# A change to a kernel

A Trainium2 kernel in Tile for eight cores. Each change is traced through the code before it is run; then its result is given, and at the end why.

## The inputs

From the reference program:

~~~python
D_MODEL = 1024
BATCH = 1
SEQ = 256
DEPTH = 1
CHUNK = 64
Q_BLOCK = 128
EPS = 1e-6
N_HEADS = 16
N_KV_HEADS = 4
HEAD_DIM = 64
ROPE_DIM = HEAD_DIM // 4
ROPE_THETA = 500000.0
IDX_HEADS = 8
IDX_DIM = 64
TOPK_MAX = 256
SSD_D_INNER = 2 * D_MODEL
SSD_HEAD_DIM = 64
SSD_HEADS = SSD_D_INNER // SSD_HEAD_DIM
SSD_GROUPS = 4
SSD_STATE = 128
SSD_CONV = 4
SSD_XBC = SSD_D_INNER + 2 * SSD_GROUPS * SSD_STATE
N_EXPERT_GROUPS = 4
EXPERTS_PER_GROUP = 8
EXPERT_TOPK = 2
EXPERT_HIDDEN = 256
Q_W = N_HEADS * HEAD_DIM
KV_W = N_KV_HEADS * HEAD_DIM
IQ_W = IDX_HEADS * IDX_DIM
SPLITS = (Q_W, KV_W, KV_W, IQ_W, IDX_DIM, IDX_HEADS, SSD_D_INNER, SSD_XBC, SSD_HEADS, D_MODEL, D_MODEL)
IN_PROJ_W = sum(SPLITS)
kernel_name = "hybrid_dsa_ssd_hiermoe_block"
~~~

The reference program's inputs, by name, type and shape, before any split over the cores:

~~~text
x: bfloat16 [1, 256, 1024]
attn_norm: bfloat16 [1, 1024]
w_in: bfloat16 [1, 1024, 9320]
q_norm: bfloat16 [1, 64]
k_norm: bfloat16 [1, 64]
idx_k_norm: bfloat16 [1, 64]
conv_w: bfloat16 [1, 4, 3072]
conv_b: bfloat16 [1, 3072]
dt_bias: bfloat16 [1, 32]
a_log: bfloat16 [1, 32]
d_skip: bfloat16 [1, 32]
ssd_norm: bfloat16 [1, 2048]
w_attn_branch: bfloat16 [1, 1024, 1024]
w_ssd_branch: bfloat16 [1, 2048, 1024]
w_out: bfloat16 [1, 1024, 1024]
ffn_norm: bfloat16 [1, 1024]
w_route_group: bfloat16 [1, 1024, 4]
b_route_group: bfloat16 [1, 4]
w_route_expert: bfloat16 [1, 1024, 32]
b_route_expert: bfloat16 [1, 32]
w_gate: bfloat16 [1, 4, 8, 1024, 256]
w_up: bfloat16 [1, 4, 8, 1024, 256]
w_down: bfloat16 [1, 4, 8, 256, 1024]
~~~

## The kernel

This version passes the check below. Parts that the changes do not touch are left out, as marked.

~~~python
import numpy as np
import concourse.bass as bass
from concourse import mybir
from concourse.kernels.custom_comms import mesh
F32 = mybir.dt.float32
BF = mybir.dt.bfloat16
ACT = mybir.ActivationFunctionType
ALU = mybir.AluOpType
AX = mybir.AxisListType
G = [list(range(8))]
C8 = ("core_a", "core_b", "hbm")
NEG = -1.0e30
EPS = 1e-6
def input_shard_spec():
    return {
        "w_attn_branch": (None, C8, None),
        "w_ssd_branch": (None, C8, None),
        "w_gate": (None, ("core_a", "core_b"), "hbm", None, None),
        "w_up": (None, ("core_a", "core_b"), "hbm", None, None),
        "w_down": (None, ("core_a", "core_b"), "hbm", None, None),
    }
def _tables():
    half = 8
    inv = np.float32(500000.0) ** (-np.arange(half, dtype=np.float32) * np.float32(2.0) / np.float32(16))
    ang = np.arange(256, dtype=np.float32)[:, None] * inv[None, :].astype(np.float32)
    c, s = np.cos(ang.astype(np.float64)), np.sin(ang.astype(np.float64))
    perm = np.zeros((128, 128))
    for b in (0, 64):
        for d in range(8):
            perm[b + d, b + 8 + d] = 1; perm[b + 8 + d, b + d] = 1
    cos2, sin2 = np.ones((128, 256)), np.zeros((128, 256))
    for b in (0, 64):
        for d in range(8):
            cos2[b + d] = c[:, d]; cos2[b + 8 + d] = c[:, d]
            sin2[b + d] = -s[:, d]; sin2[b + 8 + d] = s[:, d]
    i = np.arange(128)
    ident = np.eye(128)
    tri = (i[:, None] <= i[None, :]) * 1.0
    negm = np.where(i[None, :] < i[:, None], NEG, 0.0)
    blk = ((i[:, None] // 64) == (i[None, :] // 64)) / 64.0
    sel3 = np.zeros((128, 4, 128))
    for h in range(4):
        for j in range(3):
            sel3[32 * j + h, h, :] = 1
    u0 = np.concatenate([tri, np.ones((128, 128))], 1)
    c16 = np.zeros((128, 2, 16)); s16 = np.zeros((128, 2, 16))
    for t in range(2):
        c16[:, t, 0:8] = c[t * 128:(t + 1) * 128]; c16[:, t, 8:16] = c16[:, t, 0:8]
        s16[:, t, 0:8] = -s[t * 128:(t + 1) * 128]; s16[:, t, 8:16] = s[t * 128:(t + 1) * 128]
    slt = np.zeros((128, 64))
    for t in range(2):
        slt[i, t * 32 + t * 16 + i % 16] = 1
    sel = ((i[:, None] % 32) == np.arange(32)[None, :]) * 1.0
    mske = (np.arange(8)[None, :] == 2 * (i[:, None] // 32)) * 1.0
    msko = (np.arange(8)[None, :] == 2 * (i[:, None] // 32) + 1) * 1.0
    pair = ((i[:, None] // 32) == (i[None, :] // 32)) & ((i[:, None] % 16) == (i[None, :] % 16))
    tab = np.concatenate([ident, perm, c16.reshape(128, 32), s16.reshape(128, 32), u0, sel, mske, msko], 1).astype(np.float32)
    tabb = np.concatenate([ident, negm, negm, sel3.reshape(128, 512), slt], 1)
    r = np.arange(256)
    adm = np.where((r[None, :] // 64) <= (r[:, None] // 64), 0.0, NEG).astype(np.float32)
    own = np.arange(8)[:, None, None] * 16 + np.arange(2)[None, :, None] * 128 + np.arange(16)[None, None, :]
    own = own.reshape(8, 32)
    cs4 = np.stack([np.tile(cos_[:, own], (1, 1, 4)) for cos_ in (cos2, sin2)], 2)
    adm8 = adm[own.reshape(-1)]
    sown = np.zeros((128, 8, 2, 128))
    for r in range(8):
        for p in range(128):
            tok = own[r, p % 32]
            sown[tok % 128, r, tok // 128, p] = 1
    cs4 = np.concatenate([cs4, sown], 2)
    return tab, adm8, cs4.reshape(128, 4096).astype(np.float32), tabb, pair.astype(np.float32)
def kernel(tc, ins, outs):
    nc = tc.nc
    V, S, P, T, Q = nc.vector, nc.scalar, nc.gpsimd, nc.tensor, nc.sync
    out = outs[0][0]
    import ml_dtypes
    tab_np, adm_np, cs_np, tabb_np, pair_np = _tables()
    tab_d = nc.inline_tensor(tab_np, name="k_tab")
    adm_d = nc.inline_tensor(adm_np, name="k_adm")
    cs_d = nc.inline_tensor(cs_np, name="k_cs")
    pair_d = nc.inline_tensor(pair_np, name="k_pair")
    tabb_d = nc.inline_tensor(tabb_np.astype(ml_dtypes.bfloat16), name="k_tabb")
    pid = Q.partition_id()
    grp = pid // 2
    pidp = P.partition_id()
    pidv = V.partition_id()
    grpp = pidp // 2
    with tc.sbuf_pool(name="sb", bufs=1) as sb, tc.sbuf_pool(name="sp_", bufs=12) as sp_, tc.sbuf_pool(name="lp_", bufs=4) as lp_, tc.psum_pool(name="pp", bufs=8) as pp:
        def st(name, shape, dt=F32, tag=None):
            return sb.tile(shape, dt, name=name, tag=tag or name)
        def tm(name, shape, dt=F32):
            n = int(np.prod(shape[1:])) * (4 if dt == F32 else 2)
            assert n <= 2048
            return (lp_ if n > 1024 else sp_).tile(shape, dt, name=name, tag="x")
        def ps(name, dt=F32):
            return pp.tile([128, 512 if dt == F32 else 1024], dt, name=name, tag="b")
# ... lines 97 to 99 left out
        for t in range(2):
            Q.dma_start(out=xt[:, t, :], in_=x[t * 128:(t + 1) * 128, :])
        tabb = st("tabb", [128, tabb_np.shape[1]], BF)
        gAb = st("gAb", [128, 8], BF)
        S.dma_start(out=gAb[:], in_=ins["attn_norm"][0].rearrange("(k p) -> p k", p=128))
        S.dma_start(out=tabb[:, 0:128], in_=tabb_d[:, 0:128])
        wi = ins["w_in"][0].rearrange("(k p) n -> p k n", p=128)
        def wload(name, off, n, tag=None):
            w = st(name, [128, 8, n], BF, tag=tag)
            Q.dma_start(out=w[:], in_=wi[:, :, bass.ds(off, n)])
            return w
        gB1 = st("gB1", [128, 3, 64], BF)
        S.dma_start(out=gB1[:, 0, :], in_=ins["idx_k_norm"][:, :].to_broadcast([128, 64]))
        wA = st("wA", [128, 8, 848], BF, tag="wA")
        w_i = wA
        Q.dma_start(out=wA[:, :, 512:584], in_=wi[:, :, 2048:2120])
        Q.dma_start(out=wA[:, :, 584:588], in_=wi[:, :, bass.ds(pid * 4 + 7240, 4)])
        Q.dma_start(out=wA[:, :, 0:512], in_=wi[:, :, 1536:2048])
        tab = st("tab", [128, tab_np.shape[1]])
        Q.dma_start(out=tab[:], in_=tab_d[:, :])
        w_B = wload("w_B", grp * 128 + 6216, 128)
        w_C = wload("w_C", grp * 128 + 6728, 128)
        Q.dma_start(out=wA[:, :, 588:716], in_=wi[:, :, bass.ds(pid * 128, 128)])
        Q.dma_start(out=wA[:, :, 716:780], in_=wi[:, :, bass.ds(grp * 64 + 1024, 64)])
        Q.dma_start(out=wA[:, :, 780:844], in_=wi[:, :, bass.ds(grp * 64 + 1280, 64)])
        cs4 = st("cs4", [128, 4, 128])
        P.dma_start(out=cs4[:].rearrange("p a n -> p (a n)"), in_=cs_d[:, bass.ds(pidp * 512, 512)])
        rw = st("rw", [5, 512], BF)
        cw = ins["conv_w"][0]
        cb = ins["conv_b"]
        P.dma_start(out=rw[0:4, 256:512].rearrange("j (a c) -> j a c", a=2), in_=cw[:, 2048:3072].rearrange("j (a c) -> j a c", a=2)[:, :, bass.ds(grpp * 128, 128)])
        P.dma_start(out=rw[4:5, 256:512].rearrange("j (a c) -> j a c", a=2), in_=cb[:, 2048:3072].rearrange("j (a c) -> j a c", a=2)[:, :, bass.ds(grpp * 128, 128)])
        P.dma_start(out=rw[0:4, 0:256], in_=cw[:, bass.ds(pidp * 256, 256)])
        P.dma_start(out=rw[4:5, 0:256], in_=cb[:, bass.ds(pidp * 256, 256)])
        hv = st("hv", [128, 3, 4], BF)
        for j, nm in enumerate(["dt_bias", "a_log", "d_skip"]):
            P.dma_start(out=hv[:, j, :], in_=ins[nm][:, bass.ds(pidp * 4, 4)].to_broadcast([128, 4]))
        adm = st("adm", [32, 256])
        P.dma_start(out=adm[:], in_=adm_d[bass.ds(pidp * 32, 32), :])
        vec = st("vec", [10, 128], BF)
        P.dma_start(out=vec[8:10, :], in_=ins["ssd_norm"][0, bass.ds(pidp * 256, 256)].rearrange("(j p) -> j p", p=128))
        xo = st("xo", [32, 1024], BF, tag="xo")
        P.dma_start(out=xo[:], in_=x.rearrange("(t r) n -> t r n", t=2)[:, bass.ds(pidp * 16, 16), :])
        Q.dma_start(out=vec[0:8, :], in_=ins["ffn_norm"][0].rearrange("(k p) -> k p", p=128))
        Q.dma_start(out=gB1[:, 1, :], in_=ins["q_norm"][:, :].to_broadcast([128, 64]))
        Q.dma_start(out=gB1[:, 2, :], in_=ins["k_norm"][:, :].to_broadcast([128, 64]))
        w_x = wload("w_x", pid * 256 + 4168, 256)
        Q.dma_start(out=tabb[:, 128:960], in_=tabb_d[:, 128:960])
        w_z = wload("w_z", pid * 256 + 2120, 256)
        w_g = st("w_g", [128, 8, 2, 128], BF)
        Q.dma_start(out=w_g[:, :, 0, :], in_=wi[:, :, bass.ds(pid * 128 + 7272, 128)])
        Q.dma_start(out=w_g[:, :, 1, :], in_=wi[:, :, bass.ds(pid * 128 + 8296, 128)])
        wa = st("wa", [128, 1024], BF)
        Q.dma_start(out=wa[:], in_=ins["w_attn_branch"][0])
        ws = st("ws", [128, 2, 1024], BF)
        Q.dma_start(out=ws[:], in_=ins["w_ssd_branch"][0].rearrange("(i p) n -> p i n", p=128))
        pair = st("pair", [128, 128])
        Q.dma_start(out=pair[:], in_=pair_d[:, :])
        wo = st("wo", [128, 8, 1024], BF)
        wov = ins["w_out"][0].rearrange("(k p) n -> p k n", p=128)
        for k in range(4):
            Q.dma_start(out=wo[:, 2 * k:2 * k + 2, :], in_=wov[:, 2 * k:2 * k + 2, :])
        rb = st("rb", [32, 36], BF)
        wrb = st("wrb", [128, 8, 36], BF)
        wdA = st("wdA", [128, 4, 2, 1024], BF, tag="wA")
        wd = [wdA[:, e] for e in range(4)]
        wgu = st("wgu", [128, 4, 2, 8, 256], BF)
        wg = [wgu[:, e, 0] for e in range(4)]
        wu = [wgu[:, e, 1] for e in range(4)]
        def loads0():
            V.memset(wgu[:, :, :, 0, 0:1], 0.0)
            V.memset(wdA[:, 0:2, 0, 0:1], 0.0)
            Q.dma_start(out=rb[:, 0:4], in_=ins["b_route_group"][:, :].to_broadcast([32, 4]))
            Q.dma_start(out=rb[:, 4:36], in_=ins["b_route_expert"][:, :].to_broadcast([32, 32]))
            Q.dma_start(out=wrb[:, :, 0:4], in_=ins["w_route_group"][0].rearrange("(k p) n -> p k n", p=128))
            Q.dma_start(out=wrb[:, :, 4:36], in_=ins["w_route_expert"][0].rearrange("(k p) n -> p k n", p=128))
            for e in range(4):
                for w, nm in ((wg[e], "w_gate"), (wu[e], "w_up")):
                    Q.dma_start(out=w, in_=ins[nm][0, 0, e].rearrange("(k p) n -> p k n", p=128))
            load_d(0)
            load_d(1)
        def load_d(e):
            Q.dma_start(out=wd[e], in_=ins["w_down"][0, 0, e].rearrange("(k p) n -> p k n", p=128))
        def loads1():
            P.memset(wdA[:, 2:4, 0, 0:1], 0.0)
            load_d(2)
            load_d(3)
        def last_trigger():
            return next(i for i in reversed(nc.cur_bb.bb.instructions) if "RemoteDMABroadcast" in type(i).__name__)
        o = 0
        def tb(n):
            nonlocal o
            a = tab[:, o:o + n]; o += n
            return a
        ident, perm, c16, s16, u0, sel, mske, msko = [tb(n) for n in (128, 128, 32, 32, 256, 32, 8, 8)]
        tri = u0[:, 0:128]
        identb, neg2 = tabb[:, 0:128], tabb[:, 128:384]
        sel3 = tabb[0:96, 384:896]
        slt = tabb[:, 896:960]
        ones = st("ones", [128, 128])
        V.memset(ones[:], 1.0)
        onesb = st("onesb", [128, 128], BF)
# ... lines 202 to 205 left out
        V.memset(eps[:], EPS)
        def rpow(o_, i_, shape_ap):
            P.tensor_tensor(o_, i_, shape_ap, ALU.pow)
        ET = mybir.EngineType
        def projT(name, lhs):
            p_ = ps(name)
            for k in range(8):
                for hl in range(2):
                    T.matmul(p_[:, 0:256], lhsT=lhs(k), rhs=xhl[:, k, hl, :], start=(k == 0 and hl == 0), stop=(k == 7 and hl == 1))
            return p_
        def projN(p_, t, n, w):
            for k in range(8):
                for hl in range(2):
                    T.matmul(p_[:, 0:n], lhsT=xhl[:, k, hl, t * 128:(t + 1) * 128], rhs=w(k), start=(k == 0 and hl == 0), stop=(k == 7 and hl == 1))
        gA = st("gA", [128, 8])
        xhl = st("xhl", [128, 8, 2, 256], BF)
# ... lines 222 to 227 left out
        RS = st("RS", [128, 256])
        cc = c16.rearrange("p (t d) -> p t d", t=2)
        sn = s16.rearrange("p (t d) -> p t d", t=2)
        with tc.manual_schedule(engines={ET.PE, ET.Activation, ET.DVE}):
# ... lines 232 to 327 left out
            acc = {}
            def cv0(i, p_):
                if p_ is None:
                    V.tensor_tensor(xc[:, i, 3:259], xc[:, i, 3:259], RS[:], ALU.mult)
                else:
                    V.tensor_tensor(xc[:, i, 3:259], p_[:, 0:256], RS[:], ALU.mult)
                acc[i] = tm(f"acc{i}", [128, 256])
                S.activation(acc[i][:], xc[:, i, 0:256], ACT.Identity, scale=vvc[:, i, 0:1], bias=vvc[:, i, 4:5])
            def cvj(i, j):
                V.scalar_tensor_tensor(acc[i][:], xc[:, i, j:j + 256], vvc[:, i, j:j + 1], acc[i][:], op0=ALU.mult, op1=ALU.add)
            def cvt(i):
                th = tm(f"th{i}", [128, 256])
                S.activation(th[:], acc[i][:], ACT.Tanh, scale=0.5)
                return th
            def cvs(i, th):
                V.scalar_tensor_tensor(sc[:, i, :], th[:], 1.0, acc[i][:], op0=ALU.add, op1=ALU.mult)
            dtv = st("dtv", [128, 2, 4])
# ... lines 345 to 360 left out
            pC = ps("xp")
            def cproj(ks):
                for k in ks:
                    for hl in range(2):
                        T.matmul(pC[:, 0:256], lhsT=w_C[:, k, :], rhs=xhl[:, k, hl, :], start=(k == 0 and hl == 0), stop=(k == 7 and hl == 1))
# ... lines 366 to 377 left out
            nac = st("nac", [128, 2, 4])
            def rnd(n=1):
                for _ in range(n):
                    V.max(m8[:], wk[:])
                    V.match_replace(wk[:], m8[:], wk[:], -3.0e38)
# ... lines 383 to 408 left out
            A = st("A", [128, 2, 3, 64], tag="A")
            VP = st("VP", [128, 2, 2, 128])
# ... lines 411 to 439 left out
            MB = st("MB", [128, 2, 256], BF)
# ... lines 441 to 470 left out
        with tc.manual_schedule(engines={ET.PE}):
# ... lines 472 to 547 left out
            GT = st("GT", [128, 2, 8, 32])
            def gate(a):
                gz = tm(f"gz{a}", [128, 256])
                V.tensor_tensor(gz[:], gpp[:, 0:256], RS[:], ALU.mult)
                S.activation(gsx[:, a].rearrange("p s (t q) -> p t s q", t=2), gz[:].rearrange("p (t s q) -> p t s q", t=2, s=8), ACT.Tanh, scale=0.5)
                mesh.tile_mesh_alltoall_device(tc, GT[:, a], gsx[:, a], "R p S f -> S p R f", replica_groups=G, stream=f"g{a}")
# ... lines 554 to 559 left out
                pt = ps("pt")
# ... lines 561 to 570 left out
            ysq = st("ysq", [128, 2, 256], tag="rel")
            def ypart(i):
                yp = ps("yp")
                for h2 in range(2):
# ... lines 575 to 594 left out
        PR = st("PR", [128, 2, 2, 2, 2, 512], BF, tag="big")
# ... lines 596 to 604 left out
        MG = st("MG", [128, 8, 2, 32], BF)
        mm = st("mm", [128, 8, 32])
        x1 = st("x1", [128, 8, 32])
        h16 = st("h16", [128, 8, 32], BF)
        HT = st("HT", [128, 2, 8, 128], BF, tag="xo4")
        sq1 = tm("sq1", [128, 8, 32])
        hg = tm("hg", [128, 8, 32])
        def partial(b, hf, lhs, w, n, mid=None):
            for t in range(2):
                pp_ = ps("pp_")
                for j in range(n):
                    for hl in range(2):
                        T.matmul(pp_[:], lhsT=lhs(j, hl)[:, t * 128:(t + 1) * 128], rhs=w(j)[:, hf * 512:(hf + 1) * 512], start=(j == 0 and hl == 0), stop=(j == n - 1 and hl == 1))
                d_ = pw[b][hf][:, t]
                S.activation(d_[:, 0, :], pp_[:], ACT.Copy)
                V.tensor_tensor(d_[:, 1, :], pp_[:], d_[:, 0, :], ALU.subtract)
                if t == 0 and mid is not None:
                    mid()
            mesh.tile_mesh_alltoall_device(tc, PR[:, b, hf].rearrange("p t a n -> p (t a n)"), pw[b][hf][:].rearrange("p t a n -> p (t a n)"), "R (S q) f -> S (R q) f", replica_groups=G, stream=f"p{b}{hf}")
        def core_sum(b, hf):
            mp_ = ps("mp_")
            for d in range(4):
                for t in range(2):
                    terms = [(0, sS[:, t, 0, :]), (1, sS[:, t, 0, :]), (0, sS[:, t, 1, :])] if b else [(0, sel16), (1, sel16)]
                    for n, (hl, r_) in enumerate(terms):
                        T.matmul(mp_[:, d * 32 + t * 16:d * 32 + t * 16 + 16], lhsT=PR[:, b, hf, t, hl, d * 128:(d + 1) * 128], rhs=r_, start=n == 0, stop=n == len(terms) - 1)
            dd = slice(hf * 4, hf * 4 + 4)
            mv = mp_[:, 0:128].rearrange("p (d q) -> p d q", d=4)
            V.scalar_tensor_tensor((mm if b else m1)[:, dd, :], GT[:, b, dd, :], 1.0, mv, op0=ALU.add, op1=ALU.mult)
            if b:
                V.tensor_tensor(mm[:, dd, :], mm[:, dd, :], m1[:, dd, :], ALU.add)
                S.activation(MG[:, dd, 0, :], mm[:, dd, :], ACT.Copy)
                V.tensor_tensor(MG[:, dd, 1, :], mm[:, dd, :], MG[:, dd, 0, :], ALU.subtract)
        def warm(n):
            wp = ps("wp")
            for k in range(n):
                T.matmul(wp[:, 0:256], lhsT=xhl[:, 0, 0, 0:128], rhs=xhl[:, 0, 0, :], start=k == 0, stop=k == n - 1)
        with tc.manual_schedule(engines={ET.PE, ET.Activation, ET.DVE}):
            ypart(1)
            fa = (lambda j, hl: yA[:, hl, :], lambda j: wa, 1)
            fs_ = (lambda j, hl: yS[:, j, hl, :], lambda j: ws[:, j, :], 2)
            partial(0, 0, *fa)
            partial(0, 1, *fa)
            sspp = ps("sspp")
            for t in range(2):
                for i in range(2):
                    T.matmul(sspp[:, t:t + 1], lhsT=ysq[:, i, t * 128:(t + 1) * 128], rhs=ones[:, 0:1], start=i == 0, stop=i == 1)
            V.tensor_copy(sso[:], sspp[:, 0:2])
            mesh.tile_mesh_alltoall_device(tc, SSo[:], sso[:], "R (S q) f -> S (R q) f", replica_groups=G, stream="q")
            partial(1, 0, *fs_)
            gate(0)
            rkp = ps("rkp")
            def rkm():
                T.matmul(rkp[:, 0:2], lhsT=pair[:], rhs=SSo[:], start=True, stop=True)
                V.tensor_scalar(rk[:], rkp[:, 0:2], 1.0 / 512, 4 * EPS, op0=ALU.mult, op1=ALU.add)
                rpow(rk[:], rk[:], mhalf[:, 0:2])
            partial(1, 1, *fs_, mid=rkm)
            for t in range(2):
                V.tensor_scalar(sS[:, t, 0, :], sel16, rk[:, t:t + 1], None, op0=ALU.mult)
            for t in range(2):
                V.scalar_tensor_tensor(sS[:, t, 1, :], sel16, rk[:, t:t + 1], sS[:, t, 0, :], op0=ALU.mult, op1=ALU.subtract)
            gpp = projT("gpp", lambda k: w_g[:, k, 1, :])
            gate(1)
            with tc.issue_after(last_trigger()):
                loads1()
            S.activation(wrf[:], wrb[:], ACT.Copy)
            core_sum(0, 0)
            core_sum(0, 1)
            warm(8)
# ... lines 674 to 677 left out
            for rh in range(2):
                for dh in range(2):
                    for d in range(4):
                        for R in range(4 * rh, 4 * rh + 4):
                            T.matmul(xps[dh][:, d * 64:(d + 1) * 64], lhsT=wo[:, R, (4 * dh + d) * 128:(4 * dh + d + 1) * 128], rhs=MG[:, R].rearrange("p a q -> p (a q)"), start=(R == 0 and d == 0), stop=(R == 7 and d == 3))
            for dh in range(2):
                dd = slice(4 * dh, 4 * dh + 4)
                xv = xps[dh][:, 0:256].rearrange("p (d a q) -> p d a q", d=4, a=2)
                V.scalar_tensor_tensor(x1[:, dd, :], xv[:, :, 0, :], 0.5, xoT[:, dd, :], op0=ALU.mult, op1=ALU.add)
                V.scalar_tensor_tensor(x1[:, dd, :], xv[:, :, 1, :], 0.5, x1[:, dd, :], op0=ALU.mult, op1=ALU.add)
                V.tensor_tensor(h16[:, dd, :], x1[:, dd, :], gF[:, dd].unsqueeze(2).to_broadcast([128, 4, 32]), ALU.mult)
                mesh.tile_mesh_allgather_device(tc, HT[:, dh], h16[:, dd, :].rearrange("p d q -> p (d q)"), "R p f -> S p R f", replica_groups=G, stream=f"h{dh}")
                S.activation(sq1[:, dd, :], x1[:, dd, :], ACT.Square)
            V.tensor_tensor(hg[:], x1[:], gF.unsqueeze(2).to_broadcast([128, 8, 32]), ALU.mult)
            warm(12)
            np_ = ps("np_")
            for d in range(8):
                T.matmul(np_[0:32, 0:1], lhsT=sq1[:, d, :], rhs=ones[:, 0:1], start=d == 0, stop=d == 7)
            r1 = st("r1", [32, 1])
            V.tensor_scalar(r1[:], np_[0:32, 0:1], 1.0 / 1024, EPS, op0=ALU.mult, op1=ALU.add)
            rpow(r1[:], r1[:], mhalf[0:32, 0:1])
            rp = ps("rp")
            for d in range(8):
                T.matmul(rp[0:32, 0:36], lhsT=hg[:, d, :], rhs=wrf[:, d, :], start=d == 0, stop=d == 7)
            rd = st("rd", [32, 32])
            V.tensor_scalar(rd[:], ident[0:32, 0:32], r1[:], None, op0=ALU.mult)
            rpb = ps("rpb")
            T.matmul(rpb[:, 0:32], lhsT=ones[0:32, :], rhs=rd[:], start=True, stop=True)
            r1f = st("r1f", [128, 32])
            V.tensor_copy(r1f[:], rpb[:, 0:32])
        R1 = st("R1", [128, 8, 32], tag="RS")
        mesh.tile_mesh_allgather_device(tc, R1[:], r1f[:], "R p f -> S p R f", replica_groups=G, stream="r")
        lg = st("lg", [32, 36])
        V.scalar_tensor_tensor(lg[:], rp[0:32, 0:36], r1[:], rb[:], op0=ALU.mult, op1=ALU.add)
        gm = st("gm", [32, 4])
        V.reduce_max(gm[:, 0:1], lg[:, 0:4], axis=AX.X)
        V.tensor_scalar(gm[:, 1:2], gm[:, 0:1], -1.0, None, op0=ALU.mult)
        ge = st("ge", [32, 4])
        S.activation(ge[:], lg[:, 0:4], ACT.Exp, bias=gm[:, 1:2], accum_out=gm[:, 2:3])
        goh = st("goh", [32, 4])
        V.tensor_scalar(goh[:], lg[:, 0:4], gm[:, 0:1], NEG, op0=ALU.is_lt, op1=ALU.mult)
        el = st("el", [32, 32])
        V.tensor_tensor(el[:].rearrange("p (g e) -> p g e", g=4), lg[:, 4:36].rearrange("p (g e) -> p g e", g=4), goh[:].unsqueeze(2).to_broadcast([32, 4, 8]), ALU.add)
        t8 = st("t8", [32, 8])
        V.max(t8[:], el[:])
        nv = st("nv", [32, 4])
        V.tensor_scalar(nv[:, 0:1], t8[:, 0:1], -1.0, None, op0=ALU.mult)
        S.activation(nv[:, 1:2], t8[:, 1:2], ACT.Exp, bias=nv[:, 0:1])
        V.tensor_scalar(nv[:, 1:2], nv[:, 1:2], 1.0, gm[:, 2:3], op0=ALU.add, op1=ALU.mult)
        V.reciprocal(nv[:, 2:3], nv[:, 1:2])
        V.tensor_scalar(nv[:, 2:3], nv[:, 2:3], 0.5, None, op0=ALU.mult)
        ex = st("ex", [32, 32])
        S.activation(ex[:], el[:], ACT.Exp, bias=nv[:, 0:1])
        cm = st("cm", [32, 32])
        V.scalar_tensor_tensor(cm[:], el[:], t8[:, 1:2], ex[:], op0=ALU.is_ge, op1=ALU.mult)
        V.tensor_scalar(cm[:], cm[:], nv[:, 2:3], r1[:], op0=ALU.mult, op1=ALU.mult)
        cd = st("cd", [32, 32, 32], BF)
        V.tensor_tensor(cd[:], cm[:].unsqueeze(2).to_broadcast([32, 32, 32]), ident[0:32, 0:32].unsqueeze(1).to_broadcast([32, 32, 32]), ALU.mult)
        cbs = st("cbs", [128, 8, 128], BF, tag="w_B")
        cdf = cd[:].rearrange("p a b -> p (a b)")
        def bcast_c():
          for i in range(2):
            cp = ps("cp")
            T.matmul(cp[:], lhsT=onesb[0:32, :], rhs=cdf[:, i * 512:(i + 1) * 512], start=True, stop=True)
            S.activation(cbs[:].rearrange("p s f -> p (s f)")[:, i * 512:(i + 1) * 512], cp[:], ACT.Copy)
        CB = st("CB", [128, 8, 4, 32], BF, tag="w_C")
        gu = {}
        last = []
        dn = [[ps("dn") for _ in range(2)] for _ in range(2)]
        with tc.manual_schedule(engines={ET.PE}):
            for e in range(5):
                if e < 4:
                    for f in range(2):
                        fs = slice(f * 128, (f + 1) * 128)
                        pr = []
                        for w in (wg[e], wu[e]):
                            ap_ = ps("ap_")
                            for k in range(8):
                                T.matmul(ap_[:, 0:256], lhsT=w[:, k, fs], rhs=HT[:, k // 4, :, (k % 4) * 32:(k % 4 + 1) * 32], start=k == 0, stop=k == 7)
                            pr.append(ap_)
                        ap_, up_ = pr
                        th = tm(f"eth{e}{f}", [128, 256])
                        gg = tm(f"eg{e}{f}", [128, 256])
                        V.tensor_tensor(gg[:], ap_[:, 0:256], R1[:].rearrange("p r q -> p (r q)"), ALU.mult)
                        S.activation(th[:], gg[:], ACT.Tanh, scale=0.5)
                        V.scalar_tensor_tensor(th[:], th[:], 1.0, gg[:], op0=ALU.add, op1=ALU.mult)
                        V.tensor_tensor(th[:], th[:], up_[:, 0:256], ALU.mult)
                        gu[e, f] = th
                if e == 0:
                    bcast_c()
                    mesh.tile_mesh_alltoall_device(tc, CB[:].rearrange("p r e q -> p r (e q)"), cbs[:], "R p S f -> S p R f", replica_groups=G)
                if e == 0:
                    continue
                for f in range(2):
                    th = gu[e - 1, f]
                    a = st(f"act{e - 1}{f}", [128, 256], BF)
                    P.tensor_tensor(a[:].rearrange("p (t r q) -> p r t q", t=2, r=8), th[:].rearrange("p (r t q) -> p r t q", r=8, t=2), CB[:, :, e - 1, :].rearrange("p r (t q) -> p r t q", t=2), ALU.mult)
                    if e < 4:
                        for hf in range(2):
                            for t in range(2):
                                T.matmul(dn[t][hf][:], lhsT=a[:, t * 128:(t + 1) * 128], rhs=wd[e - 1][:, f, hf * 512:(hf + 1) * 512], start=(e == 1 and f == 0), stop=False)
                    last = last[-1:] + [a]
                if e == 4:
                    for hf in range(2):
                        for t in range(2):
                            for f in range(2):
                                T.matmul(dn[t][hf][:], lhsT=last[f][:, t * 128:(t + 1) * 128], rhs=wd[3][:, f, hf * 512:(hf + 1) * 512], start=False, stop=f == 1)
            po = [st("po0", [128, 2, 512], BF, tag="xc"), st("po1", [128, 2, 512], BF, tag="w_x")]
            PO = [st("PO0", [128, 2, 512], BF, tag="w_z"), st("PO1", [128, 2, 512], BF, tag="xt")]
            for hf in range(2):
                S.activation(po[hf][:, 0, :], dn[0][hf][:], ACT.Copy)
                V.tensor_copy(po[hf][:, 1, :], dn[1][hf][:])
                mesh.tile_mesh_alltoall_device(tc, PO[hf][:].rearrange("p t n -> p (t n)"), po[hf][:].rearrange("p t n -> p (t n)"), "R (S q) f -> S (R q) f", replica_groups=G, stream=f"o{hf}")
            fo = st("fo", [32, 1024], BF)
            fps = []
            for hf in range(2):
                fp = ps("fp")
                for d in range(4):
                    T.matmul(fp[0:32, d * 128:(d + 1) * 128], lhsT=x1[:, hf * 4 + d, :], rhs=ident, start=d == 0, stop=False)
                fps.append(fp)
            FO = st("FO", [32, 2, 8, 512], BF, tag="big")
            ov = out.rearrange("(t r q) n -> t q r n", t=2, r=8)
            for hf in range(2):
                fp = fps[hf]
                for t in range(2):
                    T.matmul(fp[0:32, :], lhsT=slt[:, t * 32:(t + 1) * 32], rhs=PO[hf][:, t, :], start=False, stop=t == 1)
                hs = slice(hf * 512, (hf + 1) * 512)
                if hf:
                    S.activation(fo[:, hs], fp[0:32, :], ACT.Copy)
                else:
                    V.tensor_copy(fo[:, hs], fp[0:32, :])
                mesh.tile_mesh_allgather_device(tc, FO[:, hf], fo[:, hs], "R p f -> S p R f", replica_groups=G, stream=f"f{hf}")
                for t in range(2):
                    Q.dma_start(out=ov[t][:, :, hs], in_=FO[t * 16:(t + 1) * 16, hf])
~~~

## The check

Each version is built for the chip and then run in the instruction-level simulator with its race detector on. The run must end, and the outputs must be finite and agree with the reference within bounds. A version can fail by a data race, a semaphore race, a deadlock, NaN or inf, wrong values, a read of memory that it has not written, or a refusal by the build. The simulator fills memory that was never written with NaN and refuses most reads of bytes that still belong to an earlier tile. Tile gives a tile its slot at its first write; tiles of one tag take their slots in the order in which the code first writes them, while other ready work may be reordered; a deadlock over slots is found when the kernel is built.

## Change 1, to the kernel above

~~~diff
--- before.py
+++ after.py
@@ -11,6 +11,7 @@
 C8 = ("core_a", "core_b", "hbm")
 NEG = -1.0e30
 EPS = 1e-6
+CAP = 80
 def input_shard_spec():
     return {
         "w_attn_branch": (None, C8, None),
@@ -68,16 +69,17 @@
             tok = own[r, p % 32]
             sown[tok % 128, r, tok // 128, p] = 1
     cs4 = np.concatenate([cs4, sown], 2)
-    return tab, adm8, cs4.reshape(128, 4096).astype(np.float32), tabb, pair.astype(np.float32)
+    return tab, adm8, cs4.reshape(128, 4096).astype(np.float32), tabb, pair.astype(np.float32), np.tile(np.arange(1, 257), (128, 1))
 def kernel(tc, ins, outs):
     nc = tc.nc
     V, S, P, T, Q = nc.vector, nc.scalar, nc.gpsimd, nc.tensor, nc.sync
     out = outs[0][0]
     import ml_dtypes
-    tab_np, adm_np, cs_np, tabb_np, pair_np = _tables()
+    tab_np, adm_np, cs_np, tabb_np, pair_np, iota_np = _tables()
     tab_d = nc.inline_tensor(tab_np, name="k_tab")
     adm_d = nc.inline_tensor(adm_np, name="k_adm")
     cs_d = nc.inline_tensor(cs_np, name="k_cs")
+    iota_d = nc.inline_tensor(iota_np.astype(ml_dtypes.bfloat16), name="k_iota")
     pair_d = nc.inline_tensor(pair_np, name="k_pair")
     tabb_d = nc.inline_tensor(tabb_np.astype(ml_dtypes.bfloat16), name="k_tabb")
     pid = Q.partition_id()
@@ -155,6 +157,8 @@
         Q.dma_start(out=ws[:], in_=ins["w_ssd_branch"][0].rearrange("(i p) n -> p i n", p=128))
         pair = st("pair", [128, 128])
         Q.dma_start(out=pair[:], in_=pair_d[:, :])
+        iob = st("iob", [128, 256], BF)
+        Q.dma_start(out=iob[:], in_=iota_d[:, :])
         wo = st("wo", [128, 8, 1024], BF)
         wov = ins["w_out"][0].rearrange("(k p) n -> p k n", p=128)
         for k in range(4):
@@ -658,7 +662,8 @@
                 T.matmul(rkp[:, 0:2], lhsT=pair[:], rhs=SSo[:], start=True, stop=True)
                 V.tensor_scalar(rk[:], rkp[:, 0:2], 1.0 / 512, 4 * EPS, op0=ALU.mult, op1=ALU.add)
                 rpow(rk[:], rk[:], mhalf[:, 0:2])
-            partial(1, 1, *fs_, mid=rkm)
+            partial(1, 1, *fs_)
+            rkm()
             for t in range(2):
                 V.tensor_scalar(sS[:, t, 0, :], sel16, rk[:, t:t + 1], None, op0=ALU.mult)
             for t in range(2):
@@ -690,6 +695,9 @@
                 S.activation(sq1[:, dd, :], x1[:, dd, :], ACT.Square)
             V.tensor_tensor(hg[:], x1[:], gF.unsqueeze(2).to_broadcast([128, 8, 32]), ALU.mult)
             warm(12)
+            htp = ps("htp", BF)
+            for d in range(8):
+                T.transpose(htp[0:32, d * 128:(d + 1) * 128], h16[:, d, :], identb)
             np_ = ps("np_")
             for d in range(8):
                 T.matmul(np_[0:32, 0:1], lhsT=sq1[:, d, :], rhs=ones[:, 0:1], start=d == 0, stop=d == 7)
@@ -705,8 +713,14 @@
             T.matmul(rpb[:, 0:32], lhsT=ones[0:32, :], rhs=rd[:], start=True, stop=True)
             r1f = st("r1f", [128, 32])
             V.tensor_copy(r1f[:], rpb[:, 0:32])
+            htk = st("htk", [32, 1024], BF)
+            S.activation(htk[:], htp[0:32, :], ACT.Copy, scale=r1[:])
         R1 = st("R1", [128, 8, 32], tag="RS")
         mesh.tile_mesh_allgather_device(tc, R1[:], r1f[:], "R p f -> S p R f", replica_groups=G, stream="r")
+        HTK = st("HTK", [128, 2, 1024], BF, tag="w_g")
+        mesh.tile_mesh_allgather_device(tc, HTK[:], htk[:], "R (t p) k -> S (R p) t k", sizes={"t": 2}, replica_groups=G, stream="t")
+        yov = st("yov", [128, 2, 1024], tag="xhl")
+        P.memset(yov[:], 0.0)
         lg = st("lg", [32, 36])
         V.scalar_tensor_tensor(lg[:], rp[0:32, 0:36], r1[:], rb[:], op0=ALU.mult, op1=ALU.add)
         gm = st("gm", [32, 4])
@@ -720,6 +734,10 @@
         V.tensor_tensor(el[:].rearrange("p (g e) -> p g e", g=4), lg[:, 4:36].rearrange("p (g e) -> p g e", g=4), goh[:].unsqueeze(2).to_broadcast([32, 4, 8]), ALU.add)
         t8 = st("t8", [32, 8])
         V.max(t8[:], el[:])
+        sm = st("sm", [32, 32], BF)
+        V.tensor_scalar(sm[:], el[:], t8[:, 1:2], None, op0=ALU.is_ge)
+        SEL = st("SEL", [128, 2, 32], BF)
+        mesh.tile_mesh_allgather_device(tc, SEL[:], sm[:], "R (t p) k -> S (R p) t k", sizes={"t": 2}, replica_groups=G, stream="m")
         nv = st("nv", [32, 4])
         V.tensor_scalar(nv[:, 0:1], t8[:, 0:1], -1.0, None, op0=ALU.mult)
         S.activation(nv[:, 1:2], t8[:, 1:2], ACT.Exp, bias=nv[:, 0:1])
@@ -730,63 +748,166 @@
         S.activation(ex[:], el[:], ACT.Exp, bias=nv[:, 0:1])
         cm = st("cm", [32, 32])
         V.scalar_tensor_tensor(cm[:], el[:], t8[:, 1:2], ex[:], op0=ALU.is_ge, op1=ALU.mult)
-        V.tensor_scalar(cm[:], cm[:], nv[:, 2:3], r1[:], op0=ALU.mult, op1=ALU.mult)
-        cd = st("cd", [32, 32, 32], BF)
-        V.tensor_tensor(cd[:], cm[:].unsqueeze(2).to_broadcast([32, 32, 32]), ident[0:32, 0:32].unsqueeze(1).to_broadcast([32, 32, 32]), ALU.mult)
-        cbs = st("cbs", [128, 8, 128], BF, tag="w_B")
-        cdf = cd[:].rearrange("p a b -> p (a b)")
-        def bcast_c():
-          for i in range(2):
-            cp = ps("cp")
-            T.matmul(cp[:], lhsT=onesb[0:32, :], rhs=cdf[:, i * 512:(i + 1) * 512], start=True, stop=True)
-            S.activation(cbs[:].rearrange("p s f -> p (s f)")[:, i * 512:(i + 1) * 512], cp[:], ACT.Copy)
-        CB = st("CB", [128, 8, 4, 32], BF, tag="w_C")
-        gu = {}
-        last = []
-        dn = [[ps("dn") for _ in range(2)] for _ in range(2)]
-        with tc.manual_schedule(engines={ET.PE}):
-            for e in range(5):
+        cwt = st("cwt", [32, 33])
+        V.tensor_scalar(cwt[:, 0:32], cm[:], nv[:, 2:3], None, op0=ALU.mult)
+        V.tensor_copy(cwt[:, 32:33], r1[:])
+        CW = st("CW", [128, 2, 33])
+        mesh.tile_mesh_allgather_device(tc, CW[:], cwt[:], "R (t p) k -> S (R p) t k", sizes={"t": 2}, replica_groups=G, stream="w")
+        so = st("so", [128, 2, 4])
+        mk = st("mk", [128, 2])
+        pos = st("pos", [128, 3])
+        cnt = st("cnt", [1, 1], mybir.dt.int32)
+        ye0 = st("ye0", [128, 2, 1024], BF, tag="ws")
+        def weights(sfx):
+            cwo = st(f"cwo{sfx}", [128, 2, 4])
+            V.tensor_copy(cwo[:], CW[:, :, bass.ds(pidv * 4, 4)])
+            cwb = st(f"cwb{sfx}", [128, 2, 4], BF)
+            V.tensor_copy(cwb[:], cwo[:])
+            return cwo, cwb
+        def onehot(sfx, base, n):
+            pt_ = st(f"pt{sfx}", [128, 2, n], BF)
+            for t in range(2):
+                V.tensor_scalar(pt_[:, t, :], iob[:, base:base + n], pos[:, t:t + 1], mk[:, t:t + 1], op0=ALU.is_equal, op1=ALU.mult)
+            return pt_
+        def bank(name, fixed, i, dt=F32):
+            if fixed is None:
+                return ps(name, dt)
+            return fixed[i]
+        def gather(pt_, n, fixed=None):
+            hs_ = st("hs_", [128, 8, n], BF, tag="wa")
+            for kh in range(2):
+                g_ = bank("g_", fixed, kh)
+                for k in range(4):
+                    for t in range(2):
+                        T.matmul(g_[:, k * n:(k + 1) * n], lhsT=HTK[:, t, (4 * kh + k) * 128:(4 * kh + k + 1) * 128], rhs=pt_[:, t, :], start=t == 0, stop=t == 1)
+                o_ = hs_[:, 4 * kh:4 * kh + 4, :].rearrange("p k n -> p (k n)")
+                if kh:
+                    V.tensor_copy(o_, g_[:, 0:4 * n])
+                else:
+                    S.activation(o_, g_[:, 0:4 * n], ACT.Copy)
+            return hs_
+        def slot_consts(pt_, cwb, n, fixed=None):
+            tp_ = bank("tp_", fixed, 1, BF)
+            for t in range(2):
+                if fixed is None:
+                    T.transpose(tp_[0:n, t * 128:(t + 1) * 128], pt_[:, t, :], identb)
+                else:
+                    T.matmul(tp_[0:n, t * 128:(t + 1) * 128], lhsT=pt_[:, t, :], rhs=identb, start=True, stop=True)
+            ptT = st("ptT", [128, 2, 128], BF)
+            S.activation(ptT[0:n].rearrange("p t n -> p (t n)"), tp_[0:n, 0:256], ACT.Copy)
+            c_ = bank("c_", fixed, 1)
+            for e in range(3):
+                for t in range(2):
+                    T.matmul(c_[:, e * n:(e + 1) * n], lhsT=cwb[:, t, e + 1:e + 2].to_broadcast([128, 128]), rhs=pt_[:, t, :], start=t == 0, stop=t == 1)
+            cws = st("cws", [128, 3, n], tag="w_C")
+            S.activation(cws[:].rearrange("p e n -> p (e n)"), c_[:, 0:3 * n], ACT.Copy)
+            return ptT, cws
+        def experts(hs_, consts, n, fill=None, fixed=None):
+            dc = [bank("dc", fixed, 2 + i) for i in range(2)]
+            dcb = st("dcb", [128, 2, 512], BF, tag="w_B")
+            acts = {}
+            for e in range(1, 5):
                 if e < 4:
+                    u_ = bank("u_", fixed, 0)
                     for f in range(2):
-                        fs = slice(f * 128, (f + 1) * 128)
-                        pr = []
-                        for w in (wg[e], wu[e]):
-                            ap_ = ps("ap_")
+                        for gi, w in enumerate((wg[e], wu[e])):
+                            c0 = (2 * f + gi) * n
                             for k in range(8):
-                                T.matmul(ap_[:, 0:256], lhsT=w[:, k, fs], rhs=HT[:, k // 4, :, (k % 4) * 32:(k % 4 + 1) * 32], start=k == 0, stop=k == 7)
-                            pr.append(ap_)
-                        ap_, up_ = pr
-                        th = tm(f"eth{e}{f}", [128, 256])
-                        gg = tm(f"eg{e}{f}", [128, 256])
-                        V.tensor_tensor(gg[:], ap_[:, 0:256], R1[:].rearrange("p r q -> p (r q)"), ALU.mult)
-                        S.activation(th[:], gg[:], ACT.Tanh, scale=0.5)
-                        V.scalar_tensor_tensor(th[:], th[:], 1.0, gg[:], op0=ALU.add, op1=ALU.mult)
-                        V.tensor_tensor(th[:], th[:], up_[:, 0:256], ALU.mult)
-                        gu[e, f] = th
-                if e == 0:
-                    bcast_c()
-                    mesh.tile_mesh_alltoall_device(tc, CB[:].rearrange("p r e q -> p r (e q)"), cbs[:], "R p S f -> S p R f", replica_groups=G)
-                if e == 0:
-                    continue
-                for f in range(2):
-                    th = gu[e - 1, f]
-                    a = st(f"act{e - 1}{f}", [128, 256], BF)
-                    P.tensor_tensor(a[:].rearrange("p (t r q) -> p r t q", t=2, r=8), th[:].rearrange("p (r t q) -> p r t q", r=8, t=2), CB[:, :, e - 1, :].rearrange("p r (t q) -> p r t q", t=2), ALU.mult)
-                    if e < 4:
-                        for hf in range(2):
-                            for t in range(2):
-                                T.matmul(dn[t][hf][:], lhsT=a[:, t * 128:(t + 1) * 128], rhs=wd[e - 1][:, f, hf * 512:(hf + 1) * 512], start=(e == 1 and f == 0), stop=False)
-                    last = last[-1:] + [a]
-                if e == 4:
+                                T.matmul(u_[:, c0:c0 + n], lhsT=w[:, k, f * 128:(f + 1) * 128], rhs=hs_[:, k, :], start=k == 0, stop=k == 7)
+                    if e == 1:
+                        ptT, cws = consts()
+                    uv = u_[:, 0:4 * n].rearrange("p (f g n) -> p f g n", f=2, g=2)
+                    th = tm(f"eth{e}", [128, 2, n])
+                    S.activation(th[:], uv[:, :, 0, :], ACT.Tanh, scale=0.5)
+                    V.scalar_tensor_tensor(th[:], th[:], 1.0, uv[:, :, 0, :], op0=ALU.add, op1=ALU.mult)
+                    V.tensor_tensor(th[:], th[:], uv[:, :, 1, :], ALU.mult)
+                    a = st(f"ac{e}", [128, 2, n], BF)
+                    V.tensor_tensor(a[:], th[:], cws[:, e - 1, :].unsqueeze(1).to_broadcast([128, 2, n]), ALU.mult)
+                    acts[e] = a
+                if e == 4 and fill is not None:
+                    fill()
+                if e > 1:
                     for hf in range(2):
-                        for t in range(2):
-                            for f in range(2):
-                                T.matmul(dn[t][hf][:], lhsT=last[f][:, t * 128:(t + 1) * 128], rhs=wd[3][:, f, hf * 512:(hf + 1) * 512], start=False, stop=f == 1)
+                        for f in range(2):
+                            T.matmul(dc[hf][0:n, :], lhsT=acts[e - 1][:, f, :], rhs=wd[e - 1][:, f, hf * 512:(hf + 1) * 512], start=e == 2 and f == 0, stop=e == 4 and f == 1)
+            S.activation(dcb[0:n, 0, :], dc[0][0:n, :], ACT.Copy)
+            V.tensor_copy(dcb[0:n, 1, :], dc[1][0:n, :])
+            return ptT, dcb
+        with tc.manual_schedule(engines={ET.PE, ET.Activation, ET.DVE}):
+            gus = []
+            for f in range(2):
+                pr = []
+                for w in (wg[0], wu[0]):
+                    ap_ = ps("ap_")
+                    for k in range(8):
+                        T.matmul(ap_[:, 0:256], lhsT=w[:, k, f * 128:(f + 1) * 128], rhs=HT[:, k // 4, :, (k % 4) * 32:(k % 4 + 1) * 32], start=k == 0, stop=k == 7)
+                    pr.append(ap_)
+                gus.append(pr)
+            a0 = st("a0", [128, 2, 256], BF)
+            dn = [[None, None], [None, None]]
+            for f in range(2):
+                th = tm(f"eth0{f}", [128, 256])
+                gg = tm(f"eg0{f}", [128, 256])
+                V.tensor_tensor(gg[:], gus[f][0][:, 0:256], R1[:].rearrange("p r q -> p (r q)"), ALU.mult)
+                S.activation(th[:], gg[:], ACT.Tanh, scale=0.5)
+                if f == 1:
+                    pc = ps("pc")
+                    T.matmul(pc[:, 0:1], lhsT=tri, rhs=mk[:, 0:1], start=True, stop=True)
+                    T.matmul(pc[:, 1:2], lhsT=ones[:], rhs=mk[:, 0:1], start=True, stop=False)
+                    T.matmul(pc[:, 1:2], lhsT=tri, rhs=mk[:, 1:2], start=False, stop=True)
+                    T.matmul(pc[:, 2:3], lhsT=ones[:], rhs=mk[:, 0:1], start=True, stop=False)
+                    T.matmul(pc[:, 2:3], lhsT=ones[:], rhs=mk[:, 1:2], start=False, stop=True)
+                    V.tensor_copy(pos[:], pc[:, 0:3])
+                    V.tensor_copy(cnt[:], pos[0:1, 2:3])
+                V.scalar_tensor_tensor(th[:], th[:], 1.0, gg[:], op0=ALU.add, op1=ALU.mult)
+                V.tensor_tensor(a0[:, f, :].rearrange("p (t r q) -> p r t q", t=2, r=8), th[:].rearrange("p (r t q) -> p r t q", r=8, t=2), gus[f][1][:, 0:256].rearrange("p (r t q) -> p r t q", r=8, t=2), ALU.mult)
+                if f == 0:
+                    V.tensor_copy(so[:], SEL[:, :, bass.ds(pidv * 4, 4)])
+                    V.reduce_max(mk[:], so[:, :, 1:4], axis=AX.X)
+            pt_ = onehot("m", 0, CAP)
+        ENG = (ET.PE, ET.Activation, ET.DVE)
+        cv = nc.values_load(cnt[0:1, 0:1], engines=ENG, min_val=0, max_val=256)
+        with tc.If(cv > CAP):
+            _, cwb_o = weights("o")
+            fx = [ps("fx") for _ in range(3)] + [None, None]
+            fx[3] = ps("fx")
+            for c, (base, n) in enumerate(((CAP, 128), (CAP + 128, 128 - CAP))):
+                po_ = onehot(f"o{c}", base, n)
+                hs_ = gather(po_, n, fx)
+                ptT, dcb = experts(hs_, lambda: slot_consts(po_, cwb_o, n, fx), n, fixed=fx)
+                for t in range(2):
+                    for hf in range(2):
+                        sp_o = fx[hf]
+                        T.matmul(sp_o[:], lhsT=ptT[0:n, t, :], rhs=dcb[0:n, hf, :], start=True, stop=True)
+                        V.tensor_tensor(yov[:, t, hf * 512:(hf + 1) * 512], yov[:, t, hf * 512:(hf + 1) * 512], sp_o[:], ALU.add)
+        with tc.manual_schedule(engines={ET.PE, ET.Activation, ET.DVE}):
+            hs_ = gather(pt_, CAP)
+            for t in range(2):
+                for hf in range(2):
+                    dn[t][hf] = ps("dn")
+                    for f in range(2):
+                        T.matmul(dn[t][hf][:], lhsT=a0[:, f, t * 128:(t + 1) * 128], rhs=wd[0][:, f, hf * 512:(hf + 1) * 512], start=f == 0, stop=f == 1)
+            cwo, cwb = weights("m")
+            c0r = st("c0r", [128, 2])
+            V.tensor_tensor(c0r[:], cwo[:, :, 0], CW[:, :, 32], ALU.mult)
+            for t in range(2):
+                for hf in range(2):
+                    hs = slice(hf * 512, (hf + 1) * 512)
+                    V.scalar_tensor_tensor(ye0[:, t, hs], dn[t][hf][:], c0r[:, t:t + 1], yov[:, t, hs], op0=ALU.mult, op1=ALU.add)
+            scs = {}
+            def inject():
+                for hf in range(2):
+                    for t in range(2):
+                        scs[t, hf] = ps("sc_")
+                        T.matmul(scs[t, hf][:], lhsT=identb, rhs=ye0[:, t, hf * 512:(hf + 1) * 512], start=True, stop=False)
+            ptT, dcb = experts(hs_, lambda: slot_consts(pt_, cwb, CAP), CAP, fill=inject)
             po = [st("po0", [128, 2, 512], BF, tag="xc"), st("po1", [128, 2, 512], BF, tag="w_x")]
             PO = [st("PO0", [128, 2, 512], BF, tag="w_z"), st("PO1", [128, 2, 512], BF, tag="xt")]
             for hf in range(2):
-                S.activation(po[hf][:, 0, :], dn[0][hf][:], ACT.Copy)
-                V.tensor_copy(po[hf][:, 1, :], dn[1][hf][:])
+                for t in range(2):
+                    T.matmul(scs[t, hf][:], lhsT=ptT[0:CAP, t, :], rhs=dcb[0:CAP, hf, :], start=False, stop=True)
+                S.activation(po[hf][:, 0, :], scs[0, hf][:], ACT.Copy)
+                V.tensor_copy(po[hf][:, 1, :], scs[1, hf][:])
                 mesh.tile_mesh_alltoall_device(tc, PO[hf][:].rearrange("p t n -> p (t n)"), po[hf][:].rearrange("p t n -> p (t n)"), "R (S q) f -> S (R q) f", replica_groups=G, stream=f"o{hf}")
             fo = st("fo", [32, 1024], BF)
             fps = []
~~~

### Trace

1. Hunks in order.
 - `CAP = 80`, plus an iota table 1..256 in bf16 (`iota_d`, `iob`, 512 B per partition).
 - `rkm()` moves from inside `partial(1, 1)` to after it.
 - `htp` (bf16, one bank) takes eight transposes of `h16`.
 - `htk` [32,1024], then `HTK` (tag w_g), stream "t". `yov` (tag xhl) is zeroed by P.
 - `sm` to `SEL`, stream "m".
 - `cwt` to `CW`, stream "w". `cd`, `cbs`, `CB` and the `act` tiles go.
 - Expert 0 stays dense (`a0`). Experts 1 to 3 run on gathered tokens: `onehot`, `gather`, `slot_consts`, `experts`.
 - A `tc.If(cv > CAP)` handles overflow with four fixed banks.
 - The result is collected in `scs` and sent through the old `po`/`PO` exchange.

2. Iota. `np.tile(np.arange(1, 257), (128, 1))` is cast to bf16. Integers up to 256 fit eight significant bits, so every value is exact. `iob` is loaded whole, and its only readers are in `onehot`.

3. `rkm` move. Does any reader of `rk` now come first? The `sS` lines follow `rkm()`. The matmul reads `SSo`, whose exchange was issued before `partial(1, 0)`. PE gets it behind all matmuls of `partial(1, 1)`, which do not need `rk`. No cycle forms.

4. Transposes. `T.transpose(htp[0:32, d*128:(d+1)*128], h16[:, d, :], identb)` takes [128,32] to [32,128], all bf16. Columns reach 8*128 = 1024 bf16 = 2048 B, one bank. The Trainium skill's PSUM page says a 2-byte transpose writes in pairs and overwrites; runs of 128 from aligned starts are whole words. `htk` reads `htp` with `scale=r1[:]`, and `r1` is complete by then. Live at this point are at most `htp`, `np_`, `rp`, `rpb`, plus `wp` and two `xps`: 7 of 8.

5. Token order through the new gathers. `"R (t p) k -> S (R p) t k"` puts source row t*16+p of core R at partition R*16+p, half t. `xo` rows are t*128 + pid*16 + r, so partition R*16+p with half t is token t*128+R*16+p. `SEL`, `CW` and `HTK` share this map. `a0` is stored as (t r q), which gives column t*128+r*16+q: the same map. Could the partition split in the source be a DMA whose later dim steps partitions, which the skill's DMA page warns mis-addresses? The call hands over the pattern and `sizes={"t": 2}`, not an access pattern; how the helper splits it is not printed. The printed lines show no such access, so this remains a residual risk.

6. Reused tags.
 - `HTK`: 2*1024*2 = 4096 B; `w_g`: 8*2*128*2 = 4096 B, last read by `gpp`, earlier.
 - `yov`: 8192 B; `xhl`: 8*2*256*2 = 8192 B, last read by `warm(12)`, earlier on PE.
 - `ye0`: 4096 B equals `ws`. `hs_`: at most 2048 B equals `wa`.
 - `dcb`: 2048 B equals `w_B`. `cws`: 3*128*4 = 1536 B, below `w_C` at 2048.
 
 None of the old tiles is read after its successor's first write. Private growth is about 7.3 KB against 6 KB freed; the total cannot be formed from the printed lines.

7. Mask and positions. `so` is the own four columns of `SEL`, `mk` the maximum over columns 1..3. `tri` is 1 for i<=j, so `tri.T @ mk` is an inclusive count. Column 1 adds the total of half 0, column 2 both totals. Each `start=True` clears the bank's bits, but does it break an open group? Column 0 closes before column 1 starts, and column 1 before column 2, with data kept. PE needs `mk`, written by V at f=0; V waits for `pc` only at f=1. V at f=1 writes `gg` before waiting. No circular wait.

8. Slots. `onehot` compares `iob[base+j]` = base+j+1 with `pos`. Main: positions 1..80. Overflow: base 80, n 128 covers 81..208; base 208, n 48 covers 209..256. All 256 are covered, none twice. Output is 0/1 in bf16.

9. `gather`. With n=80, four column groups use 320 fp32; with n=128, exactly 512. Each k runs t=0 (start) then t=1 before the next k, so no group is open at another's start. `HTK` is fully written, so multiplying by zero gives no NaN.

10. `slot_consts`. The `cwb` broadcast as lhsT gives every output partition the slot's weight; operands are both bf16. 3*128 = 384 columns fit. In the fixed case `tp_` and `c_` are both `fx[1]`: `c_`'s first matmul must follow the ACT read of `tp_`, the same tile, so the dependency is tracked. There `tp_` is an ordinary matmul to fp32, legal. Rows 0:n of `ptT` are written and only those read.

11. `experts`, e=1: `u_` holds 4n columns, 512 at n=128. The accumulation in `dc` starts at e=2, f=0 and stops at e=4, f=1, one bank per hf. No V line takes two PSUM inputs: `th` with `uv`, `yov` with `sp_o`, `dn` with `yov`. All start at partition 0.

12. Scaling. For expert 0, tanh uses `gg` = gate*R1, and up is unscaled; `c0r` multiplies by weight and by r1 from `CW[:, :, 32]`. For the others `htk` already carries r1, so gate and up both do, and `cwt[:, 0:32]` omits it. The 0.5 is still in `nv`. The values match the old formula.

13. PSUM slots. Dense part: 4 `ap_` + `pc` = 5. The If: 4 `fx`, all earlier ones released. After it: 2 `g_` + 4 `dn` + `u_` + `tp_` = 8. `c_` then needs a release: `g_` is freed by the ACT and V copies, which come first on their queues. At e=2, `u_` and two `dc` need `dn` freed: V writes `ye0` before the expert lines, and those reads need only `dn`, `CW`, `yov`. At e=4: two `dc`, `u_` of e=3, four `scs`: 7. `fp` needs two more, after `dcb` frees `dc`, whose matmuls precede on PE. No cycle.

14. The If. `cnt` is int32, written by V from `pos[0:1, 2:3]`, loaded on PE, ACT and DVE, the only engines used inside. If untaken, `yov` holds P's zeros; if taken, V adds to them. `hs_`, `ptT`, `dcb` are rewritten after it, ordered by tag release. Each chunk writes `fx[0]` before reading it.

15. Final sum. `scs[t, hf]` opens with `ye0` through `identb`, start=True, in its own bank, and closes with start=False. Nothing else touches those banks between, so the bits stay set. `po` writes keep shapes and streams "o0", "o1".

16. Weighing: arithmetic, banks and slots close. The riskiest new access is the gather with a split partition dim, whose source and destination map closes at `"R (t p) k -> S (R p) t k"` with `sizes={"t": 2}`; next is the conditional's update of `yov`, closed by the tracked read in `ye0`. The forecast is a pass, with residual doubt about the helper and the conditional block.

Verdict before the run: it passes the check (chance of passing: 73 in 100).

### Result

The version passed the check.

## Why change 1 passed

A near version deadlocked:

~~~text
concourse.bass_interp.DeadlockException: Deadlock detected!
Tile g__1456 (needed by I-1447, BassTileConditionalBlock from kernel.py::868) is waiting for a slot of tag 'b' of pool 'pp' (bufs=8); only 4 of that tag's slots are held (by dn_1422, dn_1425, dn_1428, dn_1431), but this control-flow block can't start until as many are free as its body uses.
If the tiles on a line above must be live at the same time, raise bufs= for their tag or give some of them another tag.
Core 0, ins I-1824, InstMatmult from kernel.py::778 deadlocked waiting for instruction I-1818, InstMatmult from kernel.py::877 to start in instruction I-1824
[cut]
~~~

From that version to this one:

~~~diff
--- before.py
+++ after.py
@@ -770,8 +770,12 @@
                 V.tensor_scalar(pt_[:, t, :], iob[:, base:base + n], pos[:, t:t + 1], mk[:, t:t + 1], op0=ALU.is_equal, op1=ALU.mult)
             return pt_
-        def gather(pt_, n):
+        def bank(name, fixed, i, dt=F32):
+            if fixed is None:
+                return ps(name, dt)
+            return fixed[i]
+        def gather(pt_, n, fixed=None):
             hs_ = st("hs_", [128, 8, n], BF, tag="wa")
             for kh in range(2):
-                g_ = ps("g_")
+                g_ = bank("g_", fixed, kh)
                 for k in range(4):
                     for t in range(2):
@@ -783,11 +787,14 @@
                     S.activation(o_, g_[:, 0:4 * n], ACT.Copy)
             return hs_
-        def slot_consts(pt_, cwb, n):
-            tp_ = ps("tp_", BF)
-            for t in range(2):
-                T.transpose(tp_[0:n, t * 128:(t + 1) * 128], pt_[:, t, :], identb)
+        def slot_consts(pt_, cwb, n, fixed=None):
+            tp_ = bank("tp_", fixed, 1, BF)
+            for t in range(2):
+                if fixed is None:
+                    T.transpose(tp_[0:n, t * 128:(t + 1) * 128], pt_[:, t, :], identb)
+                else:
+                    T.matmul(tp_[0:n, t * 128:(t + 1) * 128], lhsT=pt_[:, t, :], rhs=identb, start=True, stop=True)
             ptT = st("ptT", [128, 2, 128], BF)
             S.activation(ptT[0:n].rearrange("p t n -> p (t n)"), tp_[0:n, 0:256], ACT.Copy)
-            c_ = ps("c_")
+            c_ = bank("c_", fixed, 1)
             for e in range(3):
                 for t in range(2):
@@ -796,11 +803,11 @@
             S.activation(cws[:].rearrange("p e n -> p (e n)"), c_[:, 0:3 * n], ACT.Copy)
             return ptT, cws
-        def experts(hs_, consts, n, fill=None):
-            dc = [ps("dc") for _ in range(2)]
+        def experts(hs_, consts, n, fill=None, fixed=None):
+            dc = [bank("dc", fixed, 2 + i) for i in range(2)]
             dcb = st("dcb", [128, 2, 512], BF, tag="w_B")
             acts = {}
             for e in range(1, 5):
                 if e < 4:
-                    u_ = ps("u_")
+                    u_ = bank("u_", fixed, 0)
                     for f in range(2):
                         for gi, w in enumerate((wg[e], wu[e])):
@@ -859,4 +866,21 @@
                     V.reduce_max(mk[:], so[:, :, 1:4], axis=AX.X)
             pt_ = onehot("m", 0, CAP)
+        ENG = (ET.PE, ET.Activation, ET.DVE)
+        cv = nc.values_load(cnt[0:1, 0:1], engines=ENG, min_val=0, max_val=256)
+        with tc.If(cv > CAP):
+            _, cwb_o = weights("o")
+            fx = [ps("fx") for _ in range(3)] + [None, None]
+            fx[3] = ps("fx")
+            for c, (base, n) in enumerate(((CAP, 128), (CAP + 128, 128 - CAP))):
+                po_ = onehot(f"o{c}", base, n)
+                hs_ = gather(po_, n, fx)
+                ptT, dcb = experts(hs_, lambda: slot_consts(po_, cwb_o, n, fx), n, fixed=fx)
+                for t in range(2):
+                    for hf in range(2):
+                        sp_o = fx[hf]
+                        T.matmul(sp_o[:], lhsT=ptT[0:n, t, :], rhs=dcb[0:n, hf, :], start=True, stop=True)
+                        V.tensor_tensor(yov[:, t, hf * 512:(hf + 1) * 512], yov[:, t, hf * 512:(hf + 1) * 512], sp_o[:], ALU.add)
+        with tc.manual_schedule(engines={ET.PE, ET.Activation, ET.DVE}):
+            hs_ = gather(pt_, CAP)
             for t in range(2):
                 for hf in range(2):
@@ -864,19 +888,4 @@
                     for f in range(2):
                         T.matmul(dn[t][hf][:], lhsT=a0[:, f, t * 128:(t + 1) * 128], rhs=wd[0][:, f, hf * 512:(hf + 1) * 512], start=f == 0, stop=f == 1)
-        ENG = (ET.PE, ET.Activation, ET.DVE)
-        cv = nc.values_load(cnt[0:1, 0:1], engines=ENG, min_val=0, max_val=256)
-        with tc.If(cv > CAP):
-            _, cwb_o = weights("o")
-            for c, (base, n) in enumerate(((CAP, 128), (CAP + 128, 128 - CAP))):
-                po_ = onehot(f"o{c}", base, n)
-                hs_ = gather(po_, n)
-                ptT, dcb = experts(hs_, lambda: slot_consts(po_, cwb_o, n), n)
-                for t in range(2):
-                    for hf in range(2):
-                        sp_o = ps("sp_o")
-                        T.matmul(sp_o[:], lhsT=ptT[0:n, t, :], rhs=dcb[0:n, hf, :], start=True, stop=True)
-                        V.tensor_tensor(yov[:, t, hf * 512:(hf + 1) * 512], yov[:, t, hf * 512:(hf + 1) * 512], sp_o[:], ALU.add)
-        with tc.manual_schedule(engines={ET.PE, ET.Activation, ET.DVE}):
-            hs_ = gather(pt_, CAP)
             cwo, cwb = weights("m")
             c0r = st("c0r", [128, 2])
~~~

The easiest place to break is the PSUM budget around `tc.If(cv > CAP)`. The message gives the rule: a control-flow block cannot start until as many slots of tag 'b' are free as its body uses.

In the near version the expert 0 matmuls wrote the four `dn` banks before the If. Their only reader, the `ye0` line `V.scalar_tensor_tensor(ye0[:, t, hs], dn[t][hf][:], ...)`, stood after it. That line also reads `yov`, which the block updates, so dn_1422, dn_1425, dn_1428 and dn_1431 could not be released until the block had run. The body drew fresh banks for `g_`, `tp_`, `c_`, `dc`, `u_` and `sp_o`, evidently needing more than the four free. Block and `dn` waited on each other.

Here the If stands before `hs_ = gather(pt_, CAP)` and `dn[t][hf] = ps("dn")`. The earlier `ap_` and `pc` banks have readers before the block, so no release depends on it. Inside, `fx = [ps("fx") for _ in range(3)] + [None, None]` and `fx[3] = ps("fx")` make four tiles, and `bank(...)` returns them again in both chunks. Four fit in eight. Whether either edit alone would suffice is not run.

Sharing one fp32 bank also explains the plain matmul in `slot_consts`: the fixed `tp_` is no bf16 tile.

On a chip. No chip run of this version is shown, and a pass in the simulator leaves that open.

The trace in hindsight. The forecast was right. Step 13 decided it, with "The If: 4 `fx`, all earlier ones released" and the counts of 5 before the block and 8 after it, which recount correctly. It closes the real risk but does not say that the If holds no `dn` bank because `dn` is first written after it, and step 16 ranks other places as riskier. One clause of step 13 is too strong: at e=2 `u_` can take the second freed `g_` bank, and the two `dc` can take those of `tp_` and `c_` once ACT has copied them, so none of the three strictly needs `dn` freed. Its conclusion of no cycle is unaffected. Step 5 rested on the unprinted gather helper, and step 6 could form no space total; the pass settles both for the simulator and the build. Whether the check's inputs ever take the overflow arm is not printed, so the pass does not show that the arm's arithmetic was exercised.

To carry over. When a conditional block that allocates PSUM tiles is added, count the banks held across it by tiles whose last reader comes after it, and check that the rest cover what the body uses.
